# A change to a kernel

A Trainium2 kernel in Tile. Each change is traced through the code before it is run; then its result is given, and at the end why.

## The inputs

From the reference program:

~~~python
D_MODEL = 1024
BATCH = 1
SEQ = 512
DEPTH = 2
N_MIXERS = 2
N_HEADS = 16
HEAD_DIM = 64
ATTN_WIDTH = N_HEADS * HEAD_DIM
A_KV_HEADS = 2
A_WINDOW = 128
B_KV_HEADS = 2
CMP_BLOCK = 32
CMP_STRIDE = 16
CMP_HIDDEN = 256
SEL_BLOCK = 64
SEL_TOPK = 16
SEL_LOCAL = 2
B_WINDOW = 512
REL_BUCKETS = 32
REL_MAX_DIST = 1024
D_FF = -(-(8 * D_MODEL) // (3 * 256)) * 256
BLOCK_Q = 128
SEL_QCHUNK = 64
RMS_EPS = 1e-6
NEG_INF = -1e30
FORCE_SCORE = 1e6
N_A_LAYERS = (DEPTH + 1) // 2
N_B_LAYERS = DEPTH // 2
A_QKV_WIDTH = ATTN_WIDTH + 2 * A_KV_HEADS * HEAD_DIM
B_IN_WIDTH = ATTN_WIDTH + 6 * B_KV_HEADS * HEAD_DIM + 3 * N_HEADS
kernel_name = 'hybrid_swa_sink_nsa_trunk'
_drawn_inputs = setup_inputs
def setup_inputs(seed: int = 0) -> dict:
    key = jax.random.key(seed)
    ks = jax.random.split(key, 18)
    f32 = jnp.float32
    def nrm(k, shape, scale):
        return jax.random.normal(k, shape, f32) * scale
    res_scale = (2 * DEPTH) ** -0.5
    return {
        'x': nrm(ks[0], (BATCH, SEQ, D_MODEL), 1.0),
        'rel_table': nrm(ks[1], (REL_BUCKETS, N_HEADS), 0.5),
        'attn_norm': 1.0 + nrm(ks[2], (DEPTH, D_MODEL), 0.05),
        'ffn_norm': 1.0 + nrm(ks[3], (DEPTH, D_MODEL), 0.05),
        'final_norm': 1.0 + nrm(ks[4], (D_MODEL,), 0.05),
        'a_w_qkv': nrm(ks[5], (N_A_LAYERS, D_MODEL, A_QKV_WIDTH), D_MODEL ** -0.5),
        'a_b_qkv': nrm(ks[6], (N_A_LAYERS, A_QKV_WIDTH), 0.02),
        'a_sinks': nrm(ks[7], (N_A_LAYERS, N_HEADS), 1.0),
        'a_w_o': nrm(ks[8], (N_A_LAYERS, ATTN_WIDTH, D_MODEL), ATTN_WIDTH ** -0.5 * res_scale),
        'a_b_o': nrm(ks[9], (N_A_LAYERS, D_MODEL), 0.02),
        'b_w_in': nrm(ks[10], (N_B_LAYERS, D_MODEL, B_IN_WIDTH), D_MODEL ** -0.5),
        'b_cmp_pos': nrm(ks[11], (N_B_LAYERS, 2, CMP_BLOCK, HEAD_DIM), 0.1),
        'b_cmp_w1': nrm(ks[12], (N_B_LAYERS, 2, CMP_BLOCK * HEAD_DIM, CMP_HIDDEN), (CMP_BLOCK * HEAD_DIM) ** -0.5),
        'b_cmp_w2': nrm(ks[13], (N_B_LAYERS, 2, CMP_HIDDEN, HEAD_DIM), CMP_HIDDEN ** -0.5),
        'b_w_o': nrm(ks[14], (N_B_LAYERS, ATTN_WIDTH, D_MODEL), ATTN_WIDTH ** -0.5 * res_scale),
        'ffn_w_gu': nrm(ks[15], (DEPTH, D_MODEL, 2 * D_FF), D_MODEL ** -0.5),
        'ffn_w_down': nrm(ks[16], (DEPTH, D_FF, D_MODEL), D_FF ** -0.5 * res_scale),
    }
def setup_inputs(seed=0):
    import zlib
    import numpy as np
    out = dict(_drawn_inputs(seed))
    spreads = {}
    factors = {'attn_norm': 4.902, 'a_b_qkv': 5.56, 'a_sinks': 8.0, 'b_cmp_pos': 4.373}
    for name, (base, spread) in spreads.items():
        noise = np.random.default_rng([zlib.crc32(name.encode()), seed]).standard_normal(out[name].shape)
        drawn = base * np.exp(spread * noise) if base else spread * noise
        out[name] = jnp.asarray(drawn.astype(out[name].dtype))
    for name, factor in factors.items():
        out[name] = (out[name] * factor).astype(out[name].dtype)
    return out
~~~

## The kernel

This version passes the check below. Parts that the changes do not touch are left out, as marked.

~~~python
import heapq
import numpy as np
import concourse.bass as bass
import concourse.tile as tile
from concourse import mybir
from concourse._compat import with_exitstack
F32 = mybir.dt.float32
F32R = mybir.dt.float32r
AF = mybir.ActivationFunctionType
ALU = mybir.AluOpType
AX = mybir.AxisListType
PSUM = bass.MemoryType.PSUM
P = 128
T = 512
D = 1024
KT = D // P
H = 16
DH = 64
DFF = 2816
NF = DFF // P
NQ = T // P
NPLAIN = 4
GP = 3
TH = T // 2
NEG = -1e30
BIG = 3.0e38
EPS = 1e-6
NCMP = 31
BUCKET_STARTS = [*range(17), 21, 27, 35, 46, 59, 77, 99, 128, 166, 216, 280, 363, 470]
NB = 32
RVB = 640
RVA = 384
NOP = 39
NT = 6
NPT = 2
NW = 3
NWL = 4
NRAW = 3
NBIAS = 3
BANKS = {"mm": 1, "S": 3, "PT": 2, "O": 2}
OFFS = 60
OFFA = 150
OFFB = 450
OFFL = 50
PLACE = 300
ROUNDS = 6
SPEEDS = ((337.0, 1480.0), (310.0, 1650.0), (285.0, 1850.0))
PLANS = (((285.0, 1850.0), 1.04), ((270.0, 2000.0), 1.02), ((300.0, 1700.0), 1.03))
TRIALS, NOISE = 6, 0.05
ENGINES = ("sp", "pe", "act", "dve", "pool")
UNEVEN = ("sp", "pe", "act", "pool", "dve")
IDLE, WINDOW = 2000.0, 5000.0
SLOT, TABLE_LOAD = 150.0, 1280.0
WOK = 6
def f32(ap):
    return ap.bitcast(F32)
class Steps:
    def __init__(self, **kw):
        self.__dict__.update(kw)
class Op:
    __slots__ = ("eng", "call", "cost", "preds", "after", "index", "span", "succs", "prio", "tiles", "table", "bytes", "port", "late", "first")
class Transfers:
    def __init__(self):
        self.coming, self.queues, self.now = [], {e: [] for e in ENGINES}, 0.0
    def add(self, at, op, alone):
        heapq.heappush(self.coming, (at, op.index, op, alone))
    def until(self, now, events):
        ended = []
        while True:
            active = [q for q in self.queues.values() if q]
            end = self.now + min(q[0][0] for q in active) * len(active) if active else float("inf")
            if self.coming and self.coming[0][0] <= min(end, now):
                at, _, op, alone = heapq.heappop(self.coming)
                self.pass_to(max(at, self.now), active)
                self.queues[op.eng].append([alone, op])
            elif active and end <= now:
                self.pass_to(end, active)
                ended += [(q.pop(0)[1], end) for q in active if q[0][0] <= 1e-6]
# ... lines 79 to 84 left out
    def pass_to(self, time, active):
        for q in active:
            q[0][0] -= (time - self.now) / len(active)
        self.now = time
class Rules:
    def __init__(self):
        self.busy = {e: 0.0 for e in ENGINES}
        self.port = {"dve": (0.0, 0), "pool": (0.0, 0)}
        self.uneven, self.issued, self.gaps = False, False, [(-WINDOW, 0.0)]
    def follows(self, now):
        return (self.uneven or self.issued) and now - self.busy["pool"] < 300.0
    def engines(self, now):
        return UNEVEN if self.follows(now) else ENGINES
    def held(self, op, now):
        if op.eng == "dve" and op.port:
            until, kind = self.port["pool"]
            return until if op.port >= kind else 0.0
        if op.eng == "pool":
            until, kind = self.port["dve"]
            return until if kind >= op.port else 0.0
        return 0.0
    def cost(self, op, now, noise):
        cost = op.cost * (noise if op.eng != "pe" else 1.0)
        if op.eng == "pool":
            self.uneven, self.issued = self.follows(now), op.bytes > 0
            self.port["pool"] = now + (880.0 if op.bytes else cost), op.port
        elif op.eng == "dve" and op.port:
            self.port["dve"] = now + cost, op.port
        elif op.eng == "pe":
            since = self.busy["pe"]
            if now > since + 20.0:
                self.gaps.append((since, now))
            while self.gaps and self.gaps[0][1] < now - WINDOW:
                self.gaps.pop(0)
            if sum(b - max(a, now - WINDOW) for a, b in self.gaps) > IDLE:
                cost *= 2.0
        return cost
class Scheduler:
    LATENCY = {"pe": dict(dve=197.0, act=197.0), "act": dict(dve=135.0, pe=260.0, pool=210.0, act=142.0),
               "dve": dict(act=130.0, pe=256.0, pool=203.0, dve=127.0),
               "pool": dict(pe=135.0, act=75.0, dve=100.0, pool=96.0), "sp": {}}
    TABLE = {"Exp": 1, "Tanh": 1, "Sqrt": 2, "Silu": 3}
    def __init__(self):
        self.ops, self.tiles, self.tags, self.seen, self.offset, self.first = [], {}, {}, {}, 0, False
    def tile(self, pool, shape, dtype, tag, name, bufs):
        t = pool.tile(list(shape), dtype, tag=tag, name=name, bufs=bufs)
        n = t.tensor.name
        self.tiles[n] = tag
        self.tags[tag] = bufs
        return t
    def engine(self, name, eng):
        return Steps(**{m: self.method(name, eng, m) for m in (
            "matmul transpose activation copy tensor_tensor tensor_sub tensor_scalar scalar_tensor_tensor tensor_reduce "
            "tensor_tensor_reduce tensor_copy reciprocal memset dma_start").split() if hasattr(eng, m)})
    @staticmethod
    def region(ap):
        n, dims = ap.tensor.name, [tuple(d) for d in ap.ap]
        space = str(ap.space)
        if bass.MemoryType.PSUM in space:
            return n, (0, 1, 0, 1)
        if bass.MemoryType.DRAM in space:
            lo = ap.offset + sum((c - 1) * st for st, c in dims if st < 0)
            return n, (0, 1, lo, lo + sum((c - 1) * abs(st) for st, c in dims) + 1)
        pitch = int(np.prod(list(ap.tensor.shape)[1:]))
        p0, f0 = divmod(ap.offset, pitch)
        lo = f0 + sum((c - 1) * st for st, c in dims[1:] if st < 0)
        return n, (p0, p0 + dims[0][1], lo, lo + sum((c - 1) * abs(st) for st, c in dims[1:]) + 1)
    def method(self, name, eng, m):
        def record(*args, **kw):
            reads = list(args) + [v for k, v in kw.items() if k not in ("out", "accum_out")]
            writes = [kw["out"] if "out" in kw else reads.pop(0)] + [kw[k] for k in ("accum_out",) if k in kw]
            reads = [x for x in reads if isinstance(x, bass.AP)]
            self.add(name, m, lambda: getattr(eng, m)(*args, **kw), writes, reads, args, kw)
        return record
    def add(self, name, m, call, writes, reads, args, kw):
        op = Op()
        op.eng, op.call, op.preds, op.succs, op.bytes, op.table, op.late = name, call, {}, [], 0, 0, 0.0
        op.prio = len(self.ops) + self.offset
        op.first = self.first
        n = int(np.prod([c for _, c in writes[0].ap][1:]))
        psum = any(bass.MemoryType.PSUM in str(x.space) for x in writes + reads)
        parts = writes[0].ap[0][1]
        rows = sum(int(np.prod([c for _, c in x.ap][1:])) > 1 and bass.MemoryType.PSUM not in str(x.space) for x in reads)
        if name == "pool":
            op.port = 1 if rows else 2
        else:
            op.port = 0 if name != "dve" else 1 if rows > 1 else 2 if (
                rows == 1 and not psum and m in ("tensor_scalar", "tensor_copy")) else 0
        if name == "pe":
            f4 = 1 if m == "transpose" or "float32r" in str(reads[0].dtype) else 4
            op.cost = max(n * f4 * 0.449 + 4.5, 109.0)
        elif m == "dma_start" and name != "pool":
            op.bytes = (7.2 if writes[0].tensor.name.startswith("biasA") else 4) * int(
                np.prod([c for _, c in writes[0].ap])) + 25000
            op.cost, op.late = (475.0, 0.0) if name == "sp" else (330.0, 900.0 if parts == DH or self.first else 3300.0)
        elif name == "act":
            extra = sum(isinstance(kw.get(k), bass.AP) for k in ("bias", "scale", "accum_out"))
            op.cost = n * 0.83 + 93.0 * (1 + extra) - (40.0 if psum else 0.0) + (118.0 if parts == DH else 0.0)
            if m == "activation":
                op.table = self.TABLE.get(args[2].name, 0)
        elif name == "dve":
            if m == "reciprocal":
                op.cost = n * 6.2 + 65.0
            elif m == "tensor_reduce":
                op.cost = int(np.prod([c for _, c in reads[0].ap][1:])) * 1.04 + 130.0
            elif m == "memset" or (m in ("tensor_scalar", "tensor_copy") and not psum):
                op.cost = n * 0.52 + 130.0 + 80.0 * (len(args) > 2 and isinstance(args[2], bass.AP))
            else:
                op.cost = n * 1.04 + 70.0 + (60.0 if m == "scalar_tensor_tensor" else 0.0) + (
                    110.0 if parts < P and n > 100 else 0.0) + (63.0 if isinstance(kw.get("scalar"), bass.AP) else 0.0)
        elif name == "pool":
            if m == "dma_start":
                op.bytes = 6.6 * int(np.prod([c for _, c in writes[0].ap])) + 25000
                op.cost, op.port, op.late = 620.0, 2, 900.0
            elif m == "tensor_tensor":
                op.cost = n * 2.1 + 150.0
            else:
                op.cost = n * 0.83 + 162.0 + 82.0 * sum(isinstance(x, bass.AP) for x in args[2:4])
        op.tiles = {}
        for aps, write in ((writes, True), (reads, False)):
            for ap in aps:
                t, box = self.region(ap)
                past = self.seen.setdefault(t, ([], []))
                for w in (0, 1) if write else (0,):
                    for o, q in past[w]:
                        if o is not op and q[0] < box[1] and box[0] < q[1] and q[2] < box[3] and box[2] < q[3]:
                            op.preds[o] = True
                if t in self.tiles:
                    op.tiles[t] = True
        for aps, w in ((writes, 0), (reads, 1)):
            for ap in aps:
                t, box = self.region(ap)
                self.seen[t][w].append((op, box))
        self.ops.append(op)
    def issue(self):
        ops = self.ops
        for i, op in enumerate(ops):
            op.index = i
            op.succs = []
        for op in ops:
            for p in op.preds:
                p.succs.append(op)
        for op in ops:
            op.after = [(q.index, self.lag(op, q)) for q in op.succs]
        best = None
        for speed, self.margin in PLANS:
            self.rate, self.latency = speed
            for op in ops:
                op.span = op.cost + (op.bytes / self.rate + self.latency + op.late if op.bytes else 0.0)
            far = {}
            for op in reversed(ops):
                far[op] = op.span + max((far[q] + (0.0 if q.eng == op.eng else 150.0) for q in op.succs), default=0.0)
            prio = [op.prio * PLACE - far[op] for op in ops]
            for _ in range(ROUNDS):
                self.rate, self.latency = speed
                span, order, start, given = self.plan(prio)
                prio = self.latest(start, span, given)
                mean = 0.0
                for trial in range(TRIALS):
                    self.rate, self.latency = SPEEDS[trial % len(SPEEDS)]
                    mean += self.replay(order, given, trial) / TRIALS
                if best is None or mean < best[0]:
                    best = mean, order
        for op in best[1]:
            op.call()
    def lag(self, p, q):
        return self.LATENCY[p.eng].get(q.eng, 0.0 if p.eng == "pe" else 100.0)
    def latest(self, start, span, given):
        ops = self.ops
        free = {e: 0.0 for e in ENGINES}
# ... lines 255 to 258 left out
        before = {i: [p for t in ts for p in using[t]] for i, ts in given.items()}
# ... lines 260 to 263 left out
        at = [0.0] * len(ops)
# ... lines 265 to 297 left out
    def replay(self, order, given, trial):
        ops = self.ops
        noise = np.random.RandomState(trial).rand(len(ops)) * NOISE + 1.0
        using, after, waiting = {}, [list(op.after) for op in ops], [len(op.preds) for op in ops]
        for op in ops:
            for t in op.tiles:
# ... lines 304 to 312 left out
        at, events, finish, table, left = [0.0] * len(ops), [0.0], 0.0, 0, len(ops)
        transfers = Transfers()
        def complete(op, end):
            nonlocal finish
            finish = max(finish, end)
            for k, lag in after[op.index]:
                at[k] = max(at[k], end + lag)
                waiting[k] -= 1
                if not waiting[k]:
                    heapq.heappush(events, at[k])
        while left:
# ... lines 324 to 329 left out
            while again:
                again = False
                for e in rules.engines(now):
# ... lines 333 to 335 left out
                    op = line[-1]
                    if waiting[op.index] or at[op.index] > now:
                        continue
                    other = rules.held(op, now)
# ... lines 340 to 355 left out
        return finish
    def plan(self, prio):
        ops = self.ops
        prio = [p - 1e9 * op.first for p, op in zip(prio, ops)]
# ... lines 360 to 368 left out
        first = {tag: 0 for tag in order}
# ... lines 370 to 374 left out
        events, releases = [0.0], []
        waiting = [len(op.preds) for op in ops]
        at = [0.0] * len(ops)
        start = [0.0] * len(ops)
# ... lines 379 to 381 left out
        table, left, result, transfers = 0, len(ops), [], Transfers()
# ... lines 383 to 386 left out
        def unpark(tag):
            for _ in range(min(2, len(parked[tag]))):
                _, p, i = heapq.heappop(parked[tag])
                heapq.heappush(ready[ops[i].eng], (p, i))
# ... lines 391 to 413 left out
        def complete(op, end):
# ... lines 415 to 421 left out
            for k, lag in op.after:
                at[k] = max(at[k], end + lag)
                waiting[k] -= 1
                if not waiting[k]:
                    heapq.heappush(soon[ops[k].eng], (at[k], prio[k], k))
                    heapq.heappush(events, at[k])
# ... lines 428 to 483 left out
def trunk(ctx, tc, a, out):
    ctx.enter_context(tc.manual_schedule())
    nc = tc.nc
    S = Scheduler()
    pe, dve, act, pool, sp = (S.engine(n, e) for n, e in (
        ("pe", nc.tensor), ("dve", nc.vector), ("act", nc.scalar), ("pool", nc.gpsimd), ("sp", nc.sync)))
    sb = ctx.enter_context(tc.tile_pool(name="sb", bufs=1))
    ps = ctx.enter_context(tc.tile_pool(name="ps", bufs=1, space=PSUM))
    dram = ctx.enter_context(tc.tile_pool(name="dram", bufs=1, space=bass.MemoryType.DRAM))
    def bank(tag, name=None):
        return S.tile(ps, (P, T), F32, tag, name or tag, BANKS[tag])
    def tile_of(tag, bufs, name, shape=(P, T), dtype=F32):
        return S.tile(sb, shape, dtype, tag, name, bufs)
    def operand(name, shape=(P, T), dtype=F32R):
        return tile_of("op", NOP, name, shape, dtype)
    def scratch(name, shape=(P, T)):
        return tile_of("t", NT, name, shape)
    def halves(hi, lo, src, aside):
        if aside:
            pool.tensor_scalar(hi, src, 1.0, 1.0, op0=ALU.mult, op1=ALU.mult)
            pool.tensor_tensor(lo, src, f32(hi), ALU.subtract)
        else:
            act.copy(hi, src)
            dve.tensor_sub(lo, src, f32(hi))
        return hi, lo
    def halves_by_dma(hi, lo, raw, src, aside=False):
        if aside:
            pool.tensor_scalar(lo, raw, -1.0, 1.0, op0=ALU.mult, op1=ALU.mult)
        else:
            act.activation(lo, raw, AF.Copy, scale=-1.0)
        pool.dma_start(lo, src, accum_op=ALU.add)
        if aside:
            pool.tensor_scalar(hi, raw, 1.0, 1.0, op0=ALU.mult, op1=ALU.mult)
        else:
            act.copy(hi, raw)
        return hi, lo
    def parts_of_weights():
        return tile_of("whi", NW, "whi", (P, KT * P), F32R), tile_of("wlo", NWL, "wlo", (P, KT * P), F32R)
    def weights(src, cols=KT * P, aside=False, tag="raw", bufs=NRAW, by_dma=False):
        raw = tile_of(tag, bufs, "raw", (P, KT * P), F32)[:, :cols]
        hi, lo = (t[:, :cols] for t in parts_of_weights())
        sp.dma_start(raw, src)
        if by_dma:
            return halves_by_dma(hi, lo, raw, src, aside)
        return halves(hi, lo, raw, aside)
    def step3(o, w, x, k, first, last, n=P):
        c = slice(k * n, (k + 1) * n)
        pe.matmul(o, w[0][:, c], x[0], start=first, stop=False)
        pe.matmul(o, w[0][:, c], x[1], start=False, stop=False)
        pe.matmul(o, w[1][:, c], x[0], start=False, stop=last)
    def mm3(o, w, x, n=P):
        for k in range(len(x)):
            step3(o, w, x[k], k, k == 0, k == len(x) - 1, n=n)
    def mm3_late(o, w, x, n=P):
        line = [(k, 0, xi) for k in range(len(x)) for xi in range(2)] + [(k, 1, 0) for k in range(len(x))]
        for m, (k, wi, xi) in enumerate(line):
            pe.matmul(o, w[wi][:, k * n:(k + 1) * n], x[k][xi], start=m == 0, stop=m == len(line) - 1)
    def project(src, x, n=P, tag="S", by_dma=False):
        w = weights(src, cols=KT * n, by_dma=by_dma)
        p = bank(tag)
        mm3_late(p[:n], w, x, n)
        return p
# ... lines 546 to 552 left out
    def sqrt_ahead(t):
        junk = tile_of("junk", 2, "junk", (P, 1), F32)
        act.activation(junk, t, AF.Sqrt)
    def squares(k, acc):
        sq = scratch("sq")
        act.activation(sq, h[k], AF.Square)
        if k == 0:
            sqrt_ahead(sq[:, :1])
        if k < 2:
            return acc + [sq]
        new = scratch("acc")
        dve.tensor_tensor(new, acc[0], acc[1], ALU.add)
        return [new, sq]
    def scaled(n, k):
        hi, lo = operand(f"xh{n}_{k}"), operand(f"xl{n}_{k}")
        g = gains[:, n, k:k + 1]
        act.activation(hi, h[k], AF.Copy, scale=g)
        dve.scalar_tensor_tensor(lo, h[k], g, f32(hi), op0=ALU.mult, op1=ALU.subtract)
        return hi, lo
    def rms(accs, spread=True):
# ... lines 573 to 584 left out
        dve.tensor_tensor(v, v, y, ALU.mult)
        if not spread:
            dve.scalar_tensor_tensor(y, v, 1.5, y, op0=ALU.add, op1=ALU.mult)
            return y
# ... lines 589 to 593 left out
    def rms_spread(d, queries=False):
        n = int(d.shape[1])
        p = bank("PT", "prs")
        pe.matmul(p[:, :n], f32(ones), d, start=True, stop=True)
        r = tile_of("rstd", 1, "rstd", (P, T), F32)[:, :n]
        dve.tensor_copy(r, p[:, :n])
        if not queries:
            return r
        r8 = tile_of("rstd8", 1, "rstd8", (P, T), F32)
        act.activation(r8, p, AF.Copy, scale=DH ** -0.5)
        return r, r8
    warm, idle = bank("PT", "warm"), tile_of("t", NT, "idle", (P, T), F32R)
    dve.memset(f32(idle), 1.0)
    for n in range(7):
        pe.matmul(warm, ones, idle, start=True, stop=True)
    sqrt_ahead(eps)
    S.first = True
    act.dma_start(gains, a["gains"])
    S.first = False
    rv = dram.tile([H, RVB + RVA], F32, name="rv")
    def tables():
        tab = tile_of("tab", 1, "tab", (NB + 1, H), F32)
        dve.memset(tab, NEG)
        act.dma_start(tab[:NB], a["rel_table"])
        tabs = [tile_of(t, 1, t, (NB + 1, H), F32R) for t in ("tabh", "tabl")]
        halves(*tabs, tab, False)
        for c in range(2):
# ... lines 621 to 626 left out
            for i in range(2):
                pe.matmul(p[:H], tabs[i], ohr, start=i == 0, stop=i == 1)
            act.copy(row, p[:H])
            sp.dma_start(rv[:, c * T:(c + 1) * T], row)
    tables()
# ... lines 632 to 651 left out
    nsink = tile_of("nsink", 1, "nsink", (P, H), F32)
    sp.dma_start(nsink, bass.AP(tensor=a["a_sinks"].tensor, offset=a["a_sinks"].offset, ap=[[0, P], [1, H]]))
    def toeplitz(dst, h0, n, base, cols):
        sp.dma_start(dst, bass.AP(tensor=rv.tensor, offset=rv.offset + h0 * (RVB + RVA) + base,
                                  ap=[[1, P], [RVB + RVA, n], [1, cols]]))
    def backwards(p, rstd):
        t = scratch("ev")
        dve.tensor_tensor(t[:, ::-1], p, rstd, ALU.mult)
        return t
    def both_halves(hi, lo, src, rows, bias=None):
        own = hi[rows]
        for half in (rows.start // DH, 1 - rows.start // DH):
            o = slice(half * DH, (half + 1) * DH)
            if bias is None:
                act.copy(hi[o], src[rows])
            else:
                act.activation(hi[o], src[rows], AF.Identity, bias=bias[rows])
        for half in (0, 1):
            o = slice(half * DH, (half + 1) * DH)
            if bias is None:
                dve.tensor_sub(lo[o], src[rows], f32(own))
            else:
                dve.scalar_tensor_tensor(lo[o], src[rows], bias[rows], f32(own), op0=ALU.add, op1=ALU.subtract)
    def query_pair(p, rstd, tag, bias=None):
        t = scratch("ev")
        dve.tensor_tensor(t, p, rstd, ALU.mult)
        qs = []
        for par in (0, 1):
            q = operand(f"qs{tag}_{par}")
            r, o = slice(par * DH, (par + 1) * DH), slice((1 - par) * DH, (2 - par) * DH)
            if bias is None:
                act.copy(q[r], t[r])
                (dve if par else pool).tensor_tensor(q[o], t[r], f32(q[r]), ALU.subtract)
            else:
                act.activation(q[r], t[r], AF.Identity, bias=bias[r])
                dve.scalar_tensor_tensor(q[o], t[r], bias[r], f32(q[r]), op0=ALU.add, op1=ALU.subtract)
            qs.append(q)
        return qs
    def values(t, name):
        p = bank("PT", "pv")
        for j in range(NQ):
            pe.transpose(p[:, j * P:(j + 1) * P], t[:, j * P:(j + 1) * P], ident)
        p = p.rearrange("p (j c) -> p j c", j=NQ)
        vs = []
        for g in range(2):
            v = tile_of("V", 4, f"{name}{g}", (P, NQ, P), F32R)
            c = slice(g * DH, (g + 1) * DH)
            act.copy(v[:, :, :DH], p[:, :, c])
            dve.tensor_sub(v[:, :, DH:], p[:, :, c], f32(v[:, :, :DH]))
            vs.append(v)
        return vs
    def value_steps(src, v, o, first, last, stacked=None):
        st = Steps()
        rows = 32 if stacked is not None else P
        def t():
            st.pt = bank("PT")
            for hh in range(4):
                pe.transpose(st.pt[:rows, hh * P:(hh + 1) * P], src(hh), ident)
        def hi():
            if stacked is None:
                st.pair = tile_of("PTP", NPT, "ptp", (P, 2, T), F32R)
                st.h = st.pair[:, 0]
            else:
                st.h = stacked
            act.copy(st.h[:rows], st.pt[:rows])
        def lo():
            if stacked is not None:
                dve.tensor_sub(st.h[32:64], st.pt[:32], f32(st.h[:32]))
            else:
                st.l = st.pair[:, 1]
                dve.tensor_sub(st.l, st.pt, f32(st.h))
        def pv():
            if first:
                o.bank = bank("O")
            if stacked is not None:
                pe.matmul(o.bank, v, st.h, start=False, stop=False)
            else:
                pe.matmul(o.bank, v, st.h, start=first, stop=False)
                pe.matmul(o.bank, v, st.l, start=False, stop=last)
        st.t, st.hi, st.lo, st.pv = t, hi, lo, pv
        return st
    def heads_out(o, dst, i):
        t = scratch("ot", (DH, T))
        act.copy(t, o[DH:])
        ov = o.rearrange("p (k r q) -> p k r q", k=2, r=2)
        tv = t.rearrange("p (k r q) -> p k r q", k=2, r=2)
        for par in (0, 1):
            dve.tensor_tensor(dst[par * DH:(par + 1) * DH, :, i * P:(i + 1) * P], ov[:DH, :, par, :], tv[:, :, par, :],
                              ALU.add)
    def play(unit):
        for st in unit.scores:
# ... lines 743 to 746 left out
        for st in unit.values:
# ... lines 748 to 753 left out
    def split(src, name, aside=False):
        return halves(operand(f"{name}h"), operand(f"{name}l"), src, aside)
    def query_job(src, x, rstd, qs, tag, bias=None):
        w = weights(src, aside=True, by_dma=True)
        p = bank("mm")
        mm3_late(p, w, x)
        qs += query_pair(p, rstd, tag, bias=bias)
    def out_first_half(w, x, n, src, bias=None):
        for k in range(KT):
            h[k] = operand(f"h{n}_{k}", dtype=F32)
            sp.dma_start(h[k], src[k])
        for k in range(KT):
            ws = weights(w[k][:, :WOK * P], cols=WOK * P, aside=True, by_dma=True)
            p = bank("mm")
            mm3_late(p, ws, x[:WOK])
            if bias is None:
                dve.tensor_tensor(h[k], p, h[k], ALU.add)
            else:
                dve.scalar_tensor_tensor(h[k], p, bias[:, k:k + 1], h[k], op0=ALU.add, op1=ALU.add)
# ... lines 773 to 786 left out
    def late_last(n):
        return [f for f in range(n) if f % GP < GP - 1] + [GP - 1, 2 * GP - 1]
# ... lines 789 to 857 left out
        def room():
            if not spare:
                tag, bufs, n = homes.pop(0)
                t = tile_of(tag, bufs, "xform", (P, n, 2, TH), F32R)
                spare.extend(t[:, i] for i in range(n))
            return spare.pop(0)
# ... lines 864 to 873 left out
        def put(name, src):
            hi, lo = room(), room()
            if isinstance(src, list):
                for r in range(2):
                    halves(hi[:, r], lo[:, r], src[r], False)
            else:
                halves(hi, lo, src, False)
            res[name].append((hi, lo))
# ... lines 882 to 907 left out
    def seven(srcs, y, n=KT // 2):
        U = n * P
# ... lines 910 to 919 left out
        def two(p, q):
            w = parts_of_weights()
            res = []
            for i, src in enumerate((p, q)):
                c = slice(i * U, (i + 1) * U)
                halves(w[0][:, c], w[1][:, c], src, False)
                res.append([v[:, c] for v in w])
            return res
# ... lines 928 to 935 left out
        def product(o, w, f, fresh, clear):
            line = [(k, 0, xi) for k in range(n) for xi in range(2)] + [(k, 1, 0) for k in range(n)]
            for m, (k, wi, xi) in enumerate(line):
                pe.matmul(o, w[wi][:, k * P:(k + 1) * P], y[f][k][xi], start=clear and m == 0,
                          stop=m == len(line) - 1, skip_group_check=True)
# ... lines 941 to 967 left out
    def seven_down(srcs, y, k):
        p = seven(srcs, y, GP)
        h0, h1 = h[k], h[k + 1]
        for c in (slice(0, TH), slice(TH, T)):
            dve.tensor_tensor(h0[:, c], next(p), h0[:, c], ALU.add)
        dve.tensor_tensor(h1[:, TH:], next(p), h1[:, TH:], ALU.add)
        z = next(p)
        v = h1.rearrange("p (r t) -> p r t", r=2)
        dve.tensor_tensor(v, z[:, None, :].to_broadcast([P, 2, TH]), v, ALU.add)
        dve.tensor_tensor(h1[:, :TH], next(p), h1[:, :TH], ALU.add)
        dve.tensor_tensor(h0, next(p), h0, ALU.add)
# ... lines 979 to 991 left out
    def ffn(layer, x, accs, n):
        new, sums, rstd, y, hid = [], [], None, None, []
# ... lines 994 to 1010 left out
        def plain_down(k, f0, f1, hid, line):
            ws = weights(down(k, f0, f1), cols=(f1 - f0) * P)
            p = bank(("S", "S", "O")[k % 3])
            for f in line:
                step3(p, ws, hid[f], f, f == line[0], f == line[-1])
            dve.tensor_tensor(h[k], p, h[k], ALU.add)
        for k in range(KT):
            plain_down(k, 0, NPLAIN, hid, range(NPLAIN))
        def gate(f):
            parts = seven_out([w[f, 0], w[f + GP, 0]], y)
            for g in parts:
                act.activation(g, g, AF.Silu)
            return parts
        ahead = gate(NPLAIN)
        for f0 in range(NPLAIN, NF, 2 * GP):
            f1 = f0 + 2 * GP
            hid, yh = [None] * 2 * GP, {f: [] for f in ("b11", "b21", "b22", "t1", "t2", "t3", "t4")}
            for f in range(f0, f0 + GP):
# ... lines 1029 to 1036 left out
                if f < f0 + GP - 1:
                    ahead = gate(f + 1)
                elif f1 < NF:
                    ahead = gate(f1)
            if f1 < NF:
# ... lines 1042 to 1050 left out
    KH = [tile_of("K", 4, f"kha{g}", (P, T), F32R) for g in range(2)]
    KL = [tile_of("K", 4, f"kla{g}", (P, T), F32R) for g in range(2)]
# ... lines 1053 to 1057 left out
    rstd, rstd8 = rms_spread(d, queries=True)
    dve.tensor_scalar(bq8, bq[:, :8], DH ** -0.5, None, op0=ALU.mult)
    dve.tensor_scalar(nsink, nsink, -1.0, None, op0=ALU.mult)
    t = backwards(pk, rstd)
    for g in range(2):
        both_halves(KH[g], KL[g], t, slice(g * DH, (g + 1) * DH), bias=bq[:, 8:9])
    t = backwards(pv, rstd)
    t2 = scratch("ev")
    act.activation(t2, t, AF.Identity, bias=bq[:, 9:10])
    VS = values(t2, "va")
    qs = [[], [], [], []]
    for n in range(2):
        qs[0] += query_pair(project(a["a_w_qkv"][n], x, tag=("S", "O")[n]), rstd8, f"a{n}", bias=bq8[:, n:n + 1])
    oT, nx, bias = {}, [None] * KT, {}
    def unit(gq, i):
        g = gq // 2
        nj = min(2, i + 1)
        nk = nj * P
        per = 4 // nj
        U, o = Steps(), Steps()
        kc = slice(T - (i + 1) * P, T - (i + 1) * P + nk)
        ns = nsink[:, 4 * gq:4 * gq + 4]
        def score(b):
            st = Steps()
            def s():
                if b == 0:
                    U.nm = tile_of("nm", 4, "nm", (P, 4), F32)
                    U.sm = tile_of("sm", 4, "sm", (P, 4), F32)
                    U.pp = []
                st.s = bank("S")
                for r in range(per):
                    q = qs[gq][b * per + r][:, i * P:(i + 1) * P]
                    ob = st.s[:, r * nk:(r + 1) * nk]
                    pe.matmul(ob, q, KH[g][:, kc], start=True, stop=False)
                    pe.matmul(ob, q, KL[g][:, kc], start=False, stop=True)
            def m():
                w = operand("pa", (P, per, nk + 1), F32)
                pool.tensor_copy(w[:, :, nk:], ns[:, b * per:(b + 1) * per, None])
                for r in range(per):
                    hh = b * per + r
                    U.pp.append(w[:, r])
                    dve.tensor_tensor_reduce(out=w[:, r, :nk], in0=st.s[:, r * nk:(r + 1) * nk],
                                             in1=bias[gq][:, hh, :nk], scale=-1.0, scalar=ns[:, hh:hh + 1],
                                             op0=ALU.add, op1=ALU.min, accum_out=U.nm[:, hh:hh + 1])
            def e():
                for hh in range(b * per, (b + 1) * per):
                    act.activation(U.pp[hh], U.pp[hh], AF.Exp, scale=-1.0, bias=U.nm[:, hh:hh + 1],
                                   accum_out=U.sm[:, hh:hh + 1])
            return Steps(s=s, m=m, e=e)
        def norm():
            dve.reciprocal(U.sm, U.sm)
            for hh in range(4):
                pool.tensor_scalar(
                    U.pp[hh][:, :nk], U.pp[hh][:, :nk], U.sm[:, hh:hh + 1], 1.0, op0=ALU.mult, op1=ALU.mult)
        def finish():
            heads_out(o.bank, oT[gq], i)
            if i == NQ - 1:
                for k in range(2):
                    nx[2 * gq + k] = split(oT[gq][:, k], f"oa{gq}_{k}", aside=gq < 3)
        U.scores = [score(b) for b in range(nj)]
        U.norm = norm
        U.values = [value_steps(lambda hh, j=j: U.pp[hh][:, j * P:(j + 1) * P], VS[g][:, NQ - 1 - i + j], o,
                                j == 0, j == nj - 1) for j in range(nj)]
        U.out = finish
        return U
    for gq in range(4):
        S.offset = OFFA
        if gq < 3:
            for n in range(2 * gq + 2, 2 * gq + 4):
                query_job(a["a_w_qkv"][n], x, rstd8, qs[gq + 1], f"a{n}", bias=bq8[:, n:n + 1])
        else:
            out_first_half(a["a_w_o"], nx, 1, a["x"], bias=bo)
        S.offset = 0
        bias[gq] = tile_of("bias", NBIAS, "biasA", (P, 4, 256), F32)
        toeplitz(bias[gq], 4 * gq, 4, RVB, 256)
# ... lines 1133 to 1138 left out
    hd = dram.tile([KT, P, T], F32, name="hd")
    for k in range(KT):
        sp.dma_start(hd[k], h[k])
    KW = 32 + 2 * T
    KP = KW + 32
    KH = [tile_of("K", 4, f"khb{g}", (P, KP), F32R) for g in range(2)]
    KL = [tile_of("K", 4, f"klb{g}", (P, KP), F32R) for g in range(2)]
    VC = [tile_of(f"vc{g}", 1, f"vc{g}", (P, P), F32R) for g in range(2)]
    VS = [None, None]
    pos = tile_of("pos", 1, "pos", (P, 2, 2, 8), F32)
    mask0 = tile_of("mask0", 1, "mask0", (P, 1), F32)
    def compress_split(p, rstd):
        t = scratch("ev")
        view = bass.AP(tensor=t.tensor, offset=t.offset + T - 1, ap=[list(t.ap[0]), [-1, 32], [-32, 8], [-TH, 2]])
        pairs = lambda v: v.rearrange("p (c j r) -> p c j r", j=8, r=2)
        dve.tensor_tensor(view, pairs(p), pairs(rstd), ALU.mult)
        z = operand("z", dtype=F32)
        for g in range(2):
            for par in range(2):
                act.dma_start(z[par * DH:(par + 1) * DH, g * TH:(g + 1) * TH],
                              t[g * DH:(g + 1) * DH, par * TH:(par + 1) * TH])
        return z
# ... lines 1161 to 1171 left out
            xt = tile_of(*((("bias", NBIAS), ("PTP", NPT))[s]), "xc", (P, 8, 2, 64), F32R)
# ... lines 1173 to 1175 left out
    def compress_mm(xc, s):
        p = bank("O", "pc")
        for c in range(4):
            wh, wl = weights(a["b_cmp_w1"][s, c], tag="oT", bufs=4)
            for jj in range(4):
                ws = slice(jj * 256, (jj + 1) * 256)
                xj = xc[c // 2][:, c % 2 * 4 + jj].rearrange("p h c -> p (h c)")
                pe.matmul(p[:, :256], xj, wh[:, ws], start=c == 0 and jj == 0, stop=False)
                pe.matmul(p[:, :256], xj, wl[:, ws], start=False, stop=c == 3 and jj == 3)
        return p
    def gelu(p):
        n = DH
        u, v = scratch("cu", (P, 256))[:n], scratch("cv", (P, 256))[:n]
        act.copy(u, p[DH:DH + n, :256])
        dve.tensor_tensor(u, p[:n, :256], u, ALU.add)
        act.activation(v, u, AF.Square)
        dve.tensor_scalar(v, v, 0.044715, 1.0, op0=ALU.mult, op1=ALU.add)
        dve.tensor_tensor(v, v, u, ALU.mult)
        act.activation(v, v, AF.Tanh, scale=float(np.sqrt(2.0 / np.pi)))
        dve.scalar_tensor_tensor(v, v, 1.0, u, op0=ALU.add, op1=ALU.mult)
        return v
# ... lines 1197 to 1201 left out
        hh, hl = operand("chh", (P, 2, n)), operand("chl", (P, 2, n))
        pv = p[:, :2 * n].rearrange("p (k c) -> p k c", k=2)
        act.activation(hh, pv, AF.Copy, scale=0.5)
        dve.scalar_tensor_tensor(hl, pv, 0.5, f32(hh), op0=ALU.mult, op1=ALU.subtract)
# ... lines 1206 to 1225 left out
    def keys(p, c):
        t = backwards(p, rstd)
        for g in range(2):
            both_halves(KH[g][:, c], KL[g][:, c], t, slice(g * DH, (g + 1) * DH))
    kv = lambda n, tag="S": project(a["b_w_in"][n], x, tag=tag)
    qs = [[], [], [], []]
# ... lines 1232 to 1292 left out
    PC = tile_of("u2", 1, "pch", (P, T), F32R)
# ... lines 1294 to 1298 left out
    oT, nx, bias, outs = {}, [None] * KT, {}, {}
    def unit(gq, i, b):
        g = gq // 2
        nk = (i + 1) * P
        ncm = 8 * i + 7
        per = (4, 2, 1, 1)[i]
        U = Steps()
        o = outs.setdefault((gq, i), Steps())
        pc = pcs[gq % 2][i][:, :, NCMP - ncm:NCMP]
        kc = slice(T - nk, T) if b == 0 else slice(KW - nk, KW)
        def mm(ob, hh, c):
            q = qs[gq][hh][:, i * P:(i + 1) * P]
            pe.matmul(ob, q, KH[g][:, c], start=True, stop=False)
            pe.matmul(ob, q, KL[g][:, c], start=False, stop=True)
        def score(n):
            st = Steps()
            heads = range(n * per, (n + 1) * per)
            def s():
                if n == 0:
                    U.nm = tile_of("nmb", 4, "nmb", (P, 8), F32)
                    U.sm = tile_of("smb", 4, "smb", (P, 8), F32)
                    U.pp, U.cs = [], []
                    if b == 0 and i == 3:
                        c = bank("S")
                        for hh in range(4):
                            mm(c[:, hh * 32:(hh + 1) * 32], hh, slice(T, T + 32))
                            U.cs.append(c[:, hh * 32:(hh + 1) * 32])
                st.s = {}
                if i == 0:
                    if b == 1:
                        o.both = []
                        for hh in heads:
                            ob = bank("S")[:, :2 * (P + 32)].rearrange("p (b c) -> p b c", b=2)
                            kv = lambda K: bass.AP(tensor=K.tensor, offset=K.offset + T - P,
                                                   ap=[list(K.ap[0]), [T + 32, 2], [1, P + 32]])
                            q = qs[gq][hh][:, :P]
                            pe.matmul(ob, q, kv(KH[g]), start=True, stop=False)
                            pe.matmul(ob, q, kv(KL[g]), start=False, stop=True)
                            o.both.append(ob)
                    for hh in heads:
                        st.s[hh] = o.both[hh][:, b, :P]
                        if b == 0:
                            U.cs.append(o.both[hh][:, 0, P:])
                    return
                wide = nk + 32 if b == 0 and i < 3 else nk
                fit = T // wide
                for r, hh in enumerate(heads):
                    if r % fit == 0:
                        s_ = bank("S")
                    ob = s_[:, r % fit * wide:(r % fit + 1) * wide]
                    mm(ob, hh, slice(kc.start, kc.start + wide))
                    st.s[hh] = ob[:, :nk]
                    if wide > nk:
                        U.cs.append(ob[:, nk:])
            def low(w, sc, bi, col):
                dve.tensor_tensor_reduce(out=w, in0=sc, in1=bi, scale=-1.0, scalar=BIG, op0=ALU.add, op1=ALU.min,
                                         accum_out=U.nm[:, col:col + 1])
            def m():
                w = operand("pb", (P, per, nk), F32)
                for r, hh in enumerate(heads):
                    U.pp.append(w[:, r])
                    low(w[:, r], st.s[hh], bias[gq][hh][:, :nk], hh)
                    if b == 0:
                        low(pc[:, hh], U.cs[hh][:, NCMP - ncm:NCMP], bias[gq][hh][:, 0:16 * (ncm - 1) + 1:16],
                            4 + hh)
                if b == 0 and n == 4 // per - 1:
                    pool.tensor_tensor(pc, U.nm[:, 4:8, None].to_broadcast([P, 4, ncm]), pc, ALU.subtract)
            def e():
                for hh in heads:
                    act.activation(U.pp[hh], U.pp[hh], AF.Exp, scale=-1.0, bias=U.nm[:, hh:hh + 1],
                                   accum_out=U.sm[:, hh:hh + 1])
                if b == 0 and n == len(U.scores) - 1:
                    act.activation(pc, pc, AF.Exp)
            return Steps(s=s, m=m, e=e)
# ... lines 1373 to 1385 left out
        def finish():
            heads_out(o.bank, oT[gq], i)
            if i == NQ - 1:
                for k in range(2):
                    nx[2 * gq + k] = split(oT[gq][:, k], f"ob{gq}_{k}", aside=gq < 3)
        U.scores = [score(n) for n in range(4 // per)]
        U.norm = norm
        U.values = [value_steps(lambda hh, j=j: U.pp[hh][:, j * P:(j + 1) * P], VS[b][g][:, NQ - 1 - i + j], o,
                                b == 1 and j == 0, b == 0 and j == i) for j in range(i + 1)]
# ... lines 1395 to 1397 left out
        U.out = finish if b == 0 else None
        return U
    for gq in range(4):
        S.offset = OFFB
# ... lines 1402 to 1406 left out
        S.offset = 0
        bias[gq] = []
        for k in range(2):
            bt = tile_of("bias", NBIAS, "bias", (P, 2, T), F32)
# ... lines 1411 to 1420 left out
def tiles_of(w, kt):
    k, n = w.shape
    return np.ascontiguousarray(w.reshape(kt, P, n // P, P).transpose(2, 1, 0, 3)).reshape(n // P, P, kt * P)
def onehot():
    bucket = np.zeros(T, np.int64)
    for b, s in enumerate(BUCKET_STARTS):
        bucket[s:] = b
    oh = np.zeros((NB + 1, RVB + RVA), np.float32)
    for c in range(RVB + RVA):
        u, window = (c, T) if c < RVB else (c - RVB, P)
        dist = u - (P - 1)
        oh[bucket[dist] if 0 <= dist < window else NB, c] = 1.0
    return oh
# ... lines 1434 to 1467 left out
OUTPUTS = {"first": (KT, P, T // 2), "second": (T // 2, D)}
def arrange_back(first, second):
    return np.concatenate([first.reshape(D, T // 2).T, second], axis=0)[None]
def kernel(**inputs):
    import concourse.bacc as bacc
    from concourse.bass_utils import run_bass_kernel_spmd
    arrays = {f"in_{k}": v for k, v in arrange(inputs).items()}
    nc = bacc.Bacc("TRN2", target_bir_lowering=False, num_devices=1)
    aps = {k[3:]: nc.dram_tensor(k, v.shape, mybir.dt.from_np(v.dtype), kind="ExternalInput").ap()
           for k, v in arrays.items()}
    outs = [nc.dram_tensor(f"out_{n}", s, F32, kind="ExternalOutput").ap() for n, s in OUTPUTS.items()]
    with tile.TileContext(nc) as tc:
        trunk(tc, aps, outs)
    r = run_bass_kernel_spmd(nc, [arrays], core_ids=[0])
    return arrange_back(*(np.asarray(r.results[0][f"out_{n}"]) for n in OUTPUTS))
~~~

## The check

Each version is built for the chip and then run in the instruction-level simulator with its race detector on. The run must end, and the outputs must be finite and agree with the reference within bounds. A version can fail by a data race, a semaphore race, a deadlock, NaN or inf, wrong values, a read of memory that it has not written, or a refusal by the build. The simulator fills memory that was never written with NaN and refuses most reads of bytes that still belong to an earlier tile. Tile gives a tile its slot at its first write; tiles of one tag take their slots in the order in which the code first writes them, while other ready work may be reordered; a deadlock over slots is found when the kernel is built.

## Change 1, to the kernel above

~~~diff
--- before.py
+++ after.py
@@ -46,6 +46,7 @@
 ROUNDS = 6
 SPEEDS = ((337.0, 1480.0), (310.0, 1650.0), (285.0, 1850.0))
 PLANS = (((285.0, 1850.0), 1.04), ((270.0, 2000.0), 1.02), ((300.0, 1700.0), 1.03))
+SWITCH = 150.0
 TRIALS, NOISE = 6, 0.05
 ENGINES = ("sp", "pe", "act", "dve", "pool")
 UNEVEN = ("sp", "pe", "act", "pool", "dve")
@@ -58,7 +59,7 @@
     def __init__(self, **kw):
         self.__dict__.update(kw)
 class Op:
-    __slots__ = ("eng", "call", "cost", "preds", "after", "index", "span", "succs", "prio", "tiles", "table", "bytes", "port", "late", "first")
+    __slots__ = ("eng", "call", "cost", "preds", "after", "index", "span", "succs", "prio", "tiles", "table", "bytes", "port", "late", "first", "more")
 class Transfers:
     def __init__(self):
         self.coming, self.queues, self.now = [], {e: [] for e in ENGINES}, 0.0
@@ -125,7 +126,7 @@
                "pool": dict(pe=135.0, act=75.0, dve=100.0, pool=96.0), "sp": {}}
     TABLE = {"Exp": 1, "Tanh": 1, "Sqrt": 2, "Silu": 3}
     def __init__(self):
-        self.ops, self.tiles, self.tags, self.seen, self.offset, self.first = [], {}, {}, {}, 0, False
+        self.ops, self.tiles, self.tags, self.seen, self.offset, self.first, self.pair = [], {}, {}, {}, 0, False, None
     def tile(self, pool, shape, dtype, tag, name, bufs):
         t = pool.tile(list(shape), dtype, tag=tag, name=name, bufs=bufs)
         n = t.tensor.name
@@ -173,6 +174,8 @@
         if name == "pe":
             f4 = 1 if m == "transpose" or "float32r" in str(reads[0].dtype) else 4
             op.cost = max(n * f4 * 0.449 + 4.5, 109.0)
+            if self.pair is not None:
+                op.cost *= 0.5
         elif m == "dma_start" and name != "pool":
             op.bytes = (7.2 if writes[0].tensor.name.startswith("biasA") else 4) * int(
                 np.prod([c for _, c in writes[0].ap])) + 25000
@@ -201,6 +204,15 @@
             else:
                 op.cost = n * 0.83 + 162.0 + 82.0 * sum(isinstance(x, bass.AP) for x in args[2:4])
         op.tiles = {}
+        joined = bool(self.pair)
+        if joined:
+            self.pair[0].more.append(call)
+            self.pair[0].cost += op.cost
+            op = self.pair[0]
+        elif self.pair is not None:
+            op.more, op.cost = [call], op.cost + SWITCH
+            op.call = lambda: [c() for c in op.more]
+            self.pair.append(op)
         for aps, write in ((writes, True), (reads, False)):
             for ap in aps:
                 t, box = self.region(ap)
@@ -215,7 +227,8 @@
             for ap in aps:
                 t, box = self.region(ap)
                 self.seen[t][w].append((op, box))
-        self.ops.append(op)
+        if not joined:
+            self.ops.append(op)
     def issue(self):
         ops = self.ops
         for i, op in enumerate(ops):
@@ -604,7 +617,7 @@
         return r, r8
     warm, idle = bank("PT", "warm"), tile_of("t", NT, "idle", (P, T), F32R)
     dve.memset(f32(idle), 1.0)
-    for n in range(7):
+    for n in range(13):
         pe.matmul(warm, ones, idle, start=True, stop=True)
     sqrt_ahead(eps)
     S.first = True
@@ -676,15 +689,16 @@
         t = scratch("ev")
         dve.tensor_tensor(t, p, rstd, ALU.mult)
         qs = []
+        if bias is not None:
+            hi, lo = operand(f"qh{tag}"), operand(f"ql{tag}")
+            act.activation(hi, t, AF.Identity, bias=bias)
+            dve.scalar_tensor_tensor(lo, t, bias, f32(hi), op0=ALU.add, op1=ALU.subtract)
+            return [(hi[r], lo[r]) for r in (slice(0, DH), slice(DH, P))]
         for par in (0, 1):
             q = operand(f"qs{tag}_{par}")
             r, o = slice(par * DH, (par + 1) * DH), slice((1 - par) * DH, (2 - par) * DH)
-            if bias is None:
-                act.copy(q[r], t[r])
-                (dve if par else pool).tensor_tensor(q[o], t[r], f32(q[r]), ALU.subtract)
-            else:
-                act.activation(q[r], t[r], AF.Identity, bias=bias[r])
-                dve.scalar_tensor_tensor(q[o], t[r], bias[r], f32(q[r]), op0=ALU.add, op1=ALU.subtract)
+            act.copy(q[r], t[r])
+            (dve if par else pool).tensor_tensor(q[o], t[r], f32(q[r]), ALU.subtract)
             qs.append(q)
         return qs
     def values(t, name):
@@ -1073,7 +1087,7 @@
         g = gq // 2
         nj = min(2, i + 1)
         nk = nj * P
-        per = 4 // nj
+        per = 2
         U, o = Steps(), Steps()
         kc = slice(T - (i + 1) * P, T - (i + 1) * P + nk)
         ns = nsink[:, 4 * gq:4 * gq + 4]
@@ -1083,24 +1097,29 @@
                 if b == 0:
                     U.nm = tile_of("nm", 4, "nm", (P, 4), F32)
                     U.sm = tile_of("sm", 4, "sm", (P, 4), F32)
-                    U.pp = []
-                st.s = bank("S")
-                for r in range(per):
-                    q = qs[gq][b * per + r][:, i * P:(i + 1) * P]
-                    ob = st.s[:, r * nk:(r + 1) * nk]
-                    pe.matmul(ob, q, KH[g][:, kc], start=True, stop=False)
-                    pe.matmul(ob, q, KL[g][:, kc], start=False, stop=True)
+                    U.pp = {}
+                    U.s = [bank("S") for _ in range(2)]
+                    S.pair = []
+                    for n in range(2):
+                        for step in range(3):
+                            for par in range(2):
+                                r = slice(par * DH, (par + 1) * DH)
+                                q = qs[gq][2 * n + par][step == 2][:, i * P:(i + 1) * P]
+                                pe.matmul(U.s[par][:, n * nk:(n + 1) * nk], q,
+                                          (KL if step == 1 else KH)[g][r, kc], start=step == 0, stop=step == 2)
+                    S.pair = None
+                st.s = U.s[b]
             def m():
                 w = operand("pa", (P, per, nk + 1), F32)
-                pool.tensor_copy(w[:, :, nk:], ns[:, b * per:(b + 1) * per, None])
+                pool.tensor_copy(w[:, :, nk:], ns[:, b::2, None])
                 for r in range(per):
-                    hh = b * per + r
-                    U.pp.append(w[:, r])
+                    hh = b + 2 * r
+                    U.pp[hh] = w[:, r]
                     dve.tensor_tensor_reduce(out=w[:, r, :nk], in0=st.s[:, r * nk:(r + 1) * nk],
                                              in1=bias[gq][:, hh, :nk], scale=-1.0, scalar=ns[:, hh:hh + 1],
                                              op0=ALU.add, op1=ALU.min, accum_out=U.nm[:, hh:hh + 1])
             def e():
-                for hh in range(b * per, (b + 1) * per):
+                for hh in (b, b + 2):
                     act.activation(U.pp[hh], U.pp[hh], AF.Exp, scale=-1.0, bias=U.nm[:, hh:hh + 1],
                                    accum_out=U.sm[:, hh:hh + 1])
             return Steps(s=s, m=m, e=e)
@@ -1114,7 +1133,7 @@
             if i == NQ - 1:
                 for k in range(2):
                     nx[2 * gq + k] = split(oT[gq][:, k], f"oa{gq}_{k}", aside=gq < 3)
-        U.scores = [score(b) for b in range(nj)]
+        U.scores = [score(b) for b in range(2)]
         U.norm = norm
         U.values = [value_steps(lambda hh, j=j: U.pp[hh][:, j * P:(j + 1) * P], VS[g][:, NQ - 1 - i + j], o,
                                 j == 0, j == nj - 1) for j in range(nj)]
~~~

### Trace

1. The hunks in order.
- `SWITCH = 150.0`: a cost constant.
- `Op.__slots__` gains `"more"`; `Scheduler.__init__` gains `self.pair = None`.
- `add`: PE cost is halved while `self.pair is not None`; later ops of a pair are folded into the first op, their calls kept in `op.more`; only the first is appended to `self.ops`. Touches `preds`, `tiles`, `seen`.
- Warm-up: 13 matmuls into `warm` (tag `PT`) instead of 7.
- `query_pair` with a bias: two full `op` tiles `qh`, `ql`, returned as 64-partition slices; the path without bias keeps its lines.
- Layer A `unit`: `per = 2`; `U.s` is two `S` banks; twelve matmuls with K = 64; `U.pp` becomes a dict; head index `hh = b + 2 * r`; sink slice `ns[:, b::2, None]`; `U.scores` always has two entries.

2. Does the fold keep the dependencies? At the first matmul `self.pair == []`, so `joined` is false, the `elif` sets `op.more = [call]` and appends `op` to the pair. From the second on `joined` is true and `op = self.pair[0]`. The loop over writes and reads then adds `op.preds[o]` and `op.tiles[t]` to the group op, and `o is not op` keeps it from depending on itself. No other engine's call lies between `S.pair = []` and `S.pair = None`, so every predecessor was recorded earlier and indices stay topological. The lambda closes over `op` of the first `add` call, which is not rebound there. The twelve calls are issued back to back in loop order.

3. Who writes `qh` and `ql`? `act.activation(hi, t, AF.Identity, bias=bias)` covers all 128 partitions and 512 columns; `dve.scalar_tensor_tensor(lo, t, bias, f32(hi), ...)` gives `t + bias - hi`. `bias` is `bq8[:, n:n + 1]`, a [128, 1] fp32 operand; the same two forms stand in `both_halves`. All SBUF inputs start at partition 0, which meets the equal-start-partition check (NCC_IBIR297) in the Trainium skill, "VectorE: DVE Perf Modes". The list returned is `(hi[0:64], lo[0:64])`, `(hi[64:128], lo[64:128])`, so `qs[gq][k]` is still head `4*gq + k`, and the count of `op` tiles per call is still two. Layer B calls without bias and gets the old stacked form.

4. The products. `both_halves` writes `hi[o]` and `lo[o]` for both halves, so `KH[g][0:64]` and `KH[g][64:128]` both hold K-hi of group g, likewise `KL`. The old pair of matmuls with q stacked as hi/lo summed four terms. The new steps are: step 0, `[False]` = q-hi with `KH`; step 1, q-hi with `KL`; step 2, `[True]` = q-lo with `KH`. Only lo·lo is dropped, a second-order term, the same three-term scheme as `step3` for the projections. The bias and the scale `rstd8` reach the scores as before.

5. Operands of the new matmuls. For `par = 0`, `q` starts at partition 0 and `KH[g][0:64, kc]` too; for `par = 1` both start at 64. The Trainium skill, "TensorE: Matmul & The Clock Gate", says the tile row comes from where both operands start in SBUF, at 0/32/64/96, and the column from the output's start; here rows 0 or 64, column 0, M = 128. Both operands are `F32R`. A K = 64 `float32r` matmul at row 64 has no precedent in the printed lines, and the Trainium skill does not say it is barred; the builder's own check is the open risk.

6. Row tiles and banks. The Trainium skill, "PSUM — Partial Sum Buffer", warns that two TensorE writes from different row tiles into one bank collide. Is a bank written by both row tiles? The output is `U.s[par]`, and the row slice `r` is set by the same `par`: bank 0 only from rows 0–63, bank 1 only from rows 64–127. `U.s[0]` and `U.s[1]` are two live tiles and so two banks. When a later unit takes a slot with the other parity, its first write follows the slot's release, which follows the DVE reads, which follow the earlier matmuls. The neighbours on PE after the group include full-height transposes, value matmuls and projections into `PT`, `O`, `mm`.

7. Accumulation bits, per bank, in order: (n0, step 0, start), (n0, 1), (n0, 2, stop), (n1, 0, start), (n1, 1), (n1, 2, stop). The start of n1 clears the bank's bits after n0 has finished; data of n0 stays. Interleaving is only across the two banks. Columns: i = 0 has nk = 128, ranges 0–128 and 128–256; i = 1..3 have nk = 256, ranges 0–256 and 256–512, exactly 512 fp32. `kc` at i = 0 is 384–512, at i = 1 256–512, at i = 3 0–256, unchanged.

8. Head mapping. `U.s[par]` column block n holds head `2n + par`. In `m`, `st.s = U.s[b]`, block `r`, `hh = b + 2 * r`: b = 0 gives 0, 2; b = 1 gives 1, 3. These agree. `ns[:, b::2, None]` gives sinks of heads b and b + 2 into `w[:, 0, nk]` and `w[:, 1, nk]`, matching `scalar=ns[:, hh:hh + 1]`. It is a fp32 SBUF read with step 2 on GpSimd, no PSUM. Columns read, `r * nk` to `(r + 1) * nk`, are those written in step 7; at i = 0 columns 256–512 are never read. `m` and `e` both cover `(b, b + 2)`, so all four columns of `U.nm` and `U.sm` are written before `norm`, and `U.pp` has keys 0–3 for `norm` and `src(hh)`. `score(1).s()` needs `U.s` from `score(0).s()`; `play` is partly left out, but `U.nm` already depended on that order.

9. Slots. `BANKS["S"]` is 3. The group op first-writes two `S` tiles at once; the old unit also held up to two, taken one at a time. A unit needs two free slots; the previous unit's banks are released after its four `tensor_tensor_reduce` calls, which depend on that unit's group, `bias[gq]`, `nsink` and a `pa` tile, none of which waits on the next group. `pa` is `(P, 2, nk + 1)`: 514 floats at most, against 516 for the old i = 0, so the `op` slot does not grow. At i = 0 there are now two `pa` tiles instead of one, the number that i ≥ 1 already used, out of `NOP = 39`. How `plan` and `may_take` treat an op that takes two slots of one tag is left out and is not guessed at.

10. Warm-up: six more `start=True, stop=True` writes to `warm`, same row tile, in PE program order, reading `idle` after its memset. No wait is removed by any hunk; the removed bias branch held only compute calls.

11. Weighing. No traced line gives a race, an unwritten read or a wrong index. The riskiest new access is the alternation of writes from row tiles 0 and 64, closed by `U.s[par]` sharing `par` with `r`. What remains possible lies in unseen code: the planner with a two-slot op, and the builder's acceptance of K = 64 `float32r` operands. The forecast is a pass.

Verdict before the run: it passes the check (chance of passing: 80 in 100).

### Result

The version passed the check. It also gave the right result on a Trainium2 chip.

## Why change 1 passed

A near version failed with a data race:

~~~text
PsumBankConflict: PSUM bank conflict (core 0): PE WRITE(S_184) and the earlier PE WRITE(S_184) both use PSUM bank 4, partitions 0-31, and nothing orders them: the earlier instruction is PE instruction #141 and engine PE is only synchronized with PE instructions through #122. PSUM collision: two Tensor Engine matmuls from different row tiles (stationary operands at SBUF partitions 64 and 0, tiling mode 64x128) write the same PSUM bank quadrant (partitions 0-127 and 0-127) without ordering. The PE array runs different row tiles of one tiling mode concurrently; on trn2 this is NRT error 1004 (PSUM_COLLISION) at 4 or more fp32 columns per matmul and silently wrong sums at 1-2 columns.
[cut]
~~~

From that version to this one (the hunks that bear on the fault; one other is left out):

~~~diff
--- before.py
+++ after.py
@@ -1098,13 +1098,13 @@
                     U.nm = tile_of("nm", 4, "nm", (P, 4), F32)
                     U.sm = tile_of("sm", 4, "sm", (P, 4), F32)
-                    U.pp = []
+                    U.pp = {}
                     U.s = [bank("S") for _ in range(2)]
                     S.pair = []
-                    for heads in ((0, 3), (2, 1)):
+                    for n in range(2):
                         for step in range(3):
-                            for hh in heads:
-                                r = slice(hh % 2 * DH, (hh % 2 + 1) * DH)
-                                q = qs[gq][hh][step == 2][:, i * P:(i + 1) * P]
-                                pe.matmul(U.s[hh // 2][:, hh % 2 * nk:(hh % 2 + 1) * nk], q,
+                            for par in range(2):
+                                r = slice(par * DH, (par + 1) * DH)
+                                q = qs[gq][2 * n + par][step == 2][:, i * P:(i + 1) * P]
+                                pe.matmul(U.s[par][:, n * nk:(n + 1) * nk], q,
                                           (KL if step == 1 else KH)[g][r, kc], start=step == 0, stop=step == 2)
                     S.pair = None
~~~

The score matmuls now contract over 64 partitions, so they alternate between two row tiles: `r = slice(par * DH, (par + 1) * DH)` starts the operands at partition 0 or 64. The deciding rule stands in the Trainium skill, "PSUM — Partial Sum Buffer", and the message repeats it: two row tiles of one tiling mode must not write one bank quadrant unordered, and program order on TensorE does not separate them. The line that keeps it is the output `U.s[par]`, which takes its bank from the same `par` as `r`, so each bank of a unit sees one row tile only.

The near version took the bank from `hh // 2` and the row tile from `hh % 2`. With `((0, 3), (2, 1))`, `U.s[0]` received head 0 (row 0), then head 1 (row 64); `U.s[1]` received head 3 (row 64), then head 2 (row 0). Within a pass the alternation kept adjacent matmuls in different banks, but the second pass changed each bank's row tile with no wait, and where the passes meet the last matmul of head 3 and the first of head 2 are adjacent writes to `U.s[1]`. The message names that: two PE writes of `S_184` in bank 4, stationary operands at partitions 64 and 0. It does not name the heads; likely 0 and 1, or 3 and 2.

The old matmuls into a shared `S` bank contracted over all 128 partitions, so one row tile wrote it.

The trace in hindsight. Step 6 decided it: "`U.s[par]`, and the row slice `r` is set by the same `par`", the very link that the near version lacks.

The result settles both open doubts: the build accepts `float32r` operands of 64 partitions at row 64 (step 5), and the planner places an op that takes two `S` tiles without deadlock (step 9). The chip run adds that the three-term product of step 4 gave the right result.

Step 8 rested on the partly left-out `play` for `score(0).s()` preceding `score(1).s()`. Step 9 rested on `plan` and `may_take`, and step 6's remark on PE neighbours on unseen scheduling.

To carry over. When a change splits a matmul into 64-partition contractions whose operands start at partitions 0 and 64, list for each PSUM bank every row tile that writes it over the whole loop, not only in adjacent instructions. The index that picks the bank should be the index that picks the row slice.
